# A change to a kernel

A Trainium2 kernel in raw Bass. Each change is traced through the code before it is run; then its result is given, and at the end why.

## The inputs

From the reference program:

~~~python
D_MODEL = 1024
BATCH = 1
SEQ = 1024
DEPTH = 2
GRID_W = 64
CTX_LEN = 256
N_MIXERS = 2
D_RNN = 1024
RG_HEADS = 8
RG_BLOCK = D_RNN // RG_HEADS
RG_CONV = 4
RG_C = 8.0
POOL_WINDOWS = (2, 4, 8, 16)
N_POOL_GROUPS = len(POOL_WINDOWS)
POOL_GROUP = D_MODEL // N_POOL_GROUPS
D_FF = 3 * D_MODEL
FFN_CONV = 3
N_MOD = 6
N_RG_LAYERS = (DEPTH + 1) // 2
N_POOL_LAYERS = DEPTH // 2
EPS = 1e-6
kernel_name = "hybrid_rglru_pool_dit_trunk"
_drawn_inputs = setup_inputs
def setup_inputs(seed: int = 0) -> dict:
    key = jax.random.key(seed)
    ks = iter(jax.random.split(key, 32))
    f32 = jnp.float32
    def nrm(shape, scale):
        return jax.random.normal(next(ks), shape, f32) * scale
    a0 = jax.random.uniform(next(ks), (N_RG_LAYERS, 2, D_RNN), f32, 0.9, 0.999)
    return {
        "x": nrm((BATCH, SEQ, D_MODEL), 1.0),
        "c": nrm((BATCH, D_MODEL), 1.0),
        "ctx": nrm((BATCH, CTX_LEN, D_MODEL), 1.0),
        "c_ctx": nrm((D_MODEL,), 1.0),
        "ada_w": nrm((DEPTH, D_MODEL, N_MOD * D_MODEL), 0.5 * D_MODEL ** -0.5),
        "ada_b": nrm((DEPTH, N_MOD * D_MODEL), 0.01),
        "norm_pre_mix": 1.0 + nrm((DEPTH, D_MODEL), 0.05),
        "norm_post_mix": 1.0 + nrm((DEPTH, D_MODEL), 0.05),
        "norm_pre_ffn": 1.0 + nrm((DEPTH, D_MODEL), 0.05),
        "norm_post_ffn": 1.0 + nrm((DEPTH, D_MODEL), 0.05),
        "rg_w_in": nrm((N_RG_LAYERS, D_MODEL, 2 * D_RNN), D_MODEL ** -0.5),
        "rg_conv_w": nrm((N_RG_LAYERS, RG_CONV, D_RNN), RG_CONV ** -0.5),
        "rg_conv_b": nrm((N_RG_LAYERS, D_RNN), 0.01),
        "rg_gate_a_w": nrm((N_RG_LAYERS, 2, RG_HEADS, RG_BLOCK, RG_BLOCK), RG_BLOCK ** -0.5),
        "rg_gate_a_b": nrm((N_RG_LAYERS, 2, D_RNN), 0.01),
        "rg_gate_x_w": nrm((N_RG_LAYERS, 2, RG_HEADS, RG_BLOCK, RG_BLOCK), RG_BLOCK ** -0.5),
        "rg_gate_x_b": nrm((N_RG_LAYERS, 2, D_RNN), 0.01),
        "rg_lambda": jnp.log(a0) - jnp.log1p(-a0),
        "rg_w_out": nrm((N_RG_LAYERS, D_RNN, D_MODEL), D_RNN ** -0.5),
        "pool_w": nrm((N_POOL_LAYERS, N_POOL_GROUPS, POOL_GROUP, POOL_GROUP), POOL_GROUP ** -0.5),
        "pool_b": nrm((N_POOL_LAYERS, D_MODEL), 0.01),
        "pool_scale": 1.0 + nrm((N_POOL_LAYERS, D_MODEL), 0.1),
        "ffn_w_up": nrm((DEPTH, D_MODEL, 2 * D_FF), D_MODEL ** -0.5),
        "ffn_conv_w": nrm((DEPTH, FFN_CONV, D_FF), FFN_CONV ** -0.5),
        "ffn_conv_b": nrm((DEPTH, D_FF), 0.01),
        "ffn_w_down": nrm((DEPTH, D_FF, D_MODEL), D_FF ** -0.5),
    }
def setup_inputs(seed=0):
    import zlib
    import numpy as np
    out = dict(_drawn_inputs(seed))
    spreads = {}
    factors = {'ctx': 4.244,
     'norm_post_mix': 2.679,
     'norm_post_ffn': 2.917,
     'rg_conv_b': 6.093,
     'rg_gate_a_b': 39.289,
     'rg_gate_x_b': 23.543,
     'pool_b': 8.0,
     'ffn_conv_b': 8.0}
    for name, (base, spread) in spreads.items():
        noise = np.random.default_rng([zlib.crc32(name.encode()), seed]).standard_normal(out[name].shape)
        drawn = base * np.exp(spread * noise) if base else spread * noise
        out[name] = __import__('jax').numpy.asarray(drawn.astype(out[name].dtype))
    for name, factor in factors.items():
        out[name] = (out[name] * factor).astype(out[name].dtype)
    return out
~~~

## The kernel

This version passes the check below. Parts that the changes do not touch are left out, as marked.

~~~python
from contextlib import ExitStack
import concourse.bass as bass
from concourse import mybir
P = 128
D = 1024
T = 1024
NC_ = 256
KT = D // P
HF = 512
NH = 8
FJ = 3 * D // P
GW = 64
# ... lines 13 to 26 left out
BAND_AT = [0]
# ... lines 28 to 30 left out
ADA0 = 16
# ... lines 32 to 34 left out
LINE = 512
FR = LINE / 1024
# ... lines 37 to 40 left out
def build_trunk(nc, xT, ctxT, params, ada, wA, wB, wC, gatew, poolw, poolcnt, ident_in, outT):
    with ExitStack() as top:
        def sb(name, shape, dt=F32, scope=top):
            return scope.enter_context(nc.sbuf_tensor(name, shape, dt))
        def sem(name):
            return top.enter_context(nc.semaphore(name))
        def overlay(*plan):
            with ExitStack() as scope:
                out = []
                for n, item in enumerate(plan):
                    if isinstance(item, tuple):
                        out.append(sb(*item, scope=scope))
                    else:
                        sb(f"gap_{plan[-1][0]}_{n}", [P, int(item * 256)], scope=scope)
            return out
        M = sb("M", [P, LINE // 4 - 32])
        WC_lo, F_lo, F_lo_last = overlay(
            ("WC_lo", [P, D], F32R), ("F_lo", [P, T], F32R), ("F_lo_last", [P, T], F32R))
# ... lines 59 to 65 stand in the diff
        silu_c = sb("silu_c", [P, KT, 2])
        cA = sb("cA", [P, 4, KT])
        cG = sb("cG", [P, 4, KT])
        pbs = sb("pbs", [P, KT])
        dM = sb("dM", [P, 4])
        ident = sb("ident", [P, P])
        ones = sb("ones", [P, P])
        eps = sb("eps", [P, 1])
        rms = sb("rms", [P, KT])
        rstd = sb("rstd", [P, KT])
        rms_c = sb("rms_c", [P, 2])
        rstd_c = sb("rstd_c", [P, 2])
# ... lines 78 to 85 stand in the diff
            ("IB0", [P, TA]), ("IB1", [P, TA]), ("TH0", [P, TA]), ("TH1", [P, TA]), ("gw", [P, 4, P]))
# ... lines 87 to 93 stand in the diff
        T2_raw, = overlay(72, ("T2_raw", [P, KT // 2, HF]))
        T3_raw, = overlay(88, ("T3_raw", [P, KT // 2, HF]))
        T1_raw, = overlay(104, ("T1_raw", [P, KT // 2, HF]))
        Ub, V, F_hi, t1, U2, So_hi, So_lo, E = overlay(
            112, ("Ub", [P, T + 2]), FR - 1 / 32, ("V", [P, T]), ("F_hi", [P, T], F32R), ("t1", [P, HF]), ("U2", [P, HF]),
            ("So_hi", [P, 3 * HF], F32R), ("So_lo", [P, 3 * HF], F32R), ("E", [P, KT, P]))
# ... lines 100 to 111 left out
        OPS = {"11": (W_hi["A"], W_lo["A"], 0), "12": (W_hi["A"], W_lo["A"], HF),
# ... lines 113 to 128 left out
        def ready_at(name, t, first=False):
# ... lines 130 to 142 left out
        OUT = {"11": 2, "12": 3, "S4": 6, "S1": 7, "S2": 2, "S3": 3, "22": 2}
# ... lines 144 to 146 left out
        pool_w, spare = overlay(128 + FR, ("pool_w", [P, 2, D]), ("spare", [P, 2 * D], F32R))
        cc, cnt_row = overlay(145 + FR, ("cc", [P, 3, len(WINDOWS) * KT]), ("cnt_row", [P, P]))
        cnt3, = overlay(120 + FR, ("cnt3", [P, T]))
        cnt = (raw["C"][:], cnt1[:], Ub[:, 0:T], cnt3[:])
        ps = top.enter_context(nc.psum_tensor("ps", [P, 8, 512], F32))
        AB01, AB23, AB45, AB67 = (ps[:, b:b + 2, :] for b in (0, 2, 4, 6))
        par_full, ctx_full, const_full = sem("par_full"), sem("ctx_full"), sem("const_full")
        x_full = [sem(f"x_full{q}") for q in range(4)]
        x1_full = [sem(f"x1_full{q}") for q in range(4)]
        ada_first_full = [sem(f"ada_first_full{q}") for q in range(4)]
        e_full, e1_full = sem("ada_full"), sem("ada_unit1_full")
        raw_full = {s: sem(f"raw_full_{s}") for s in "ABC"}
        w_hi = {s: sem(f"w_hi_{s}") for s in "ABC"}
        w_ready = {s: sem(f"w_ready_{s}") for s in "ABC"}
        made, op_hi, op_ready, op_done = sem("combined"), sem("op_hi"), sem("op_ready"), sem("op_done")
        t_raw, t_hi, t_lo, t4_lo = sem("t_raw"), sem("t_hi"), sem("t_lo"), sem("t4_lo")
# ... lines 163 to 165 left out
        unit_done = {s: sem(f"unit_done_{s}") for s in "AB"}
        extra_done = sem("extra_done")
# ... lines 168 to 174 stand in the diff
        sq_made, sum_even, sum_odd = ([sem(f"{n}{h}") for h in range(2)] for n in ("sq_made", "sum_even", "sum_odd"))
        sum_both, sum_last = ([sem(f"{n}{h}") for h in range(2)] for n in ("sum_both", "sum_last"))
# ... lines 177 to 185 stand in the diff
        extra_full, extra_hi, extra_ready, out0_done = sem("extra_full"), sem("extra_hi"), sem("extra_ready"), sem("out0_done")
        y_scaled, y_evac = sem("y_scaled"), sem("y_evac")
# ... lines 188 to 205 left out
        def col(name, n=0, w=1):
            c = _COLS[name] + n
            return par[:, bass.ds(c, w)]
# ... lines 209 to 239 left out
        def adds_to(q, h, chain, pairs, tree=0):
# ... lines 241 to 253 left out
        def both_to(q, h):
            return trees_to(q, h)
# ... lines 256 to 261 stand in the diff
                return (sq4[:, p % 4] if q == 4 else sq6[:, p]), 0
            if q % 2 == 0 and q:
                return (acc + tuple(S))[p % 4], p // 4 * HF
            return acc[p] if p < 2 else S[p % 2], h * HF
        def square_cols(q, h, p):
            src, at = square_slot(q, h, p)
            return src[:, at:at + HF]
        def ssq_bank(q, h):
            return 2 if q in (3, 7) else 6 + h if q == 4 else 4 + h
        def rb_bank(q, h):
# ... lines 272 to 277 stand in the diff
            eng.wait_ge(x_new[m % 2], 8 * i + 4 * h + m // 2 + 1)
        @block.sync
        def _(sp_):
            def load_raw(s, n):
                if not (isinstance(n, int) and n == 0):
                    sp_.wait_ge(w_ready[s], n)
                if s != "C" and isinstance(n, int) and n >= NH + REPEATED:
                    n -= REPEATED
                sp_.dma_start(raw[s][:], {"A": wA, "B": wB, "C": wC}[s][n]).then_inc(raw_full[s], 16)
# ... lines 287 to 291 left out
            def load_unit(e):
                if isinstance(e, int) and e < 4:
                    sp_.wait_ge(red_made, 4 * NH + (0, 0, 2, 1)[e])
                else:
                    sp_.wait_ge(red_made, 4 * NH + e - 2)
                    if isinstance(e, int) and e == 4:
# ... lines 298 to 330 stand in the diff
                if not last:
                    sp_.wait_ge(gate_done, 4 * hd + 4)
                    sp_.dma_start(gw[:], gatew[hd + 1]).then_inc(gw_full, 16)
                load_raw("B", hd + 2)
# ... lines 335 to 340 left out
            def load_extra(L):
# ... lines 342 to 345 left out
                sp_.dma_start(raw["C"][:], wA[N_STD - REPEATED + FJ * L + 1]).then_inc(extra_full, 16)
# ... lines 347 to 444 left out
        def _(pe):
            def product(s, w_cols, pieces, first=True, last=True):
                for w, part in ((W_hi[s], 0), (W_hi[s], 1), (W_lo[s], 0)):
                    for out, hi, lo in pieces:
                        mm = pe.matmul(out, w[:, w_cols:w_cols + P], (hi, lo)[part],
                                       start=first and w is W_hi[s] and part == 0,
                                       stop=last and w is W_lo[s])
                return mm
            def piece(banks, hi, lo, k, h):
                return banks[:, h], hi[:, k, hs(h)], lo[:, k, hs(h)]
            def ada_direct(out):
                pe.wait_ge(e_full, 32)
                pe.wait_ge(e1_full, 32)
                for i, tile in enumerate((E, E_first)):
                    for k in range(KT):
                        mm = pe.matmul(out[:, i:i + 1], tile[:, k], silu_c[:, k, 0:1], start=k == 0, stop=k == KT - 1)
                mm.then_inc(ada_out, 1)
            def unit(s, n, banks):
                pe.wait_ge(w_ready[s], n + 1)
# ... lines 464 to 487 stand in the diff
                    mm = pe.matmul(out[:, i:i + 1], red[:, i], ones[:, 0:1], start=True, stop=True)
                mm.then_inc(ada_out, 1)
            def column_sums(q, h, src, at, first, last):
                for t in range(4):
                    mm = pe.matmul(ps[:, ssq_bank(q, h), 4 * h + t:4 * h + t + 1], src[:, at + t * P:at + t * P + P],
                                   ones[:, 0:1], start=first and t == 0, stop=last and t == 3)
                if last:
                    mm.then_inc(ssq_done[h], 1)
            def square_sums(q, h):
                last, total = square_slot(q, h, KT - 1), square_slot(q, h, 0)
                kind = form(q, h)
                if kind == "chain":
                    end = chain_end(q, h)
                    if q % 2 == 0:
                        for p in range(end, KT):
                            pe.wait_ge(sq_made[h], 8 * q + p + 1)
                            column_sums(q, h, *square_slot(q, h, p), p == end, False)
                    pe.wait_ge(sum_even[h], evens_to(q + 1, h))
                    column_sums(q, h, *total, q == 1 or end == KT, q != 1 or end == KT)
                    if q == 1 and end < KT:
                        pe.wait_ge(sq_made[h], 8 * q + KT)
                        column_sums(q, h, *last, False, True)
                elif kind == "late":
                    for n in range(4):
                        if n < 2:
                            pe.wait_ge((sum_even, sum_odd)[n][h], (evens_to, odds_to)[n](q + 1, h))
                        else:
                            pe.wait_ge(sq_made[h], 8 * q + n + 5)
                        column_sums(q, h, *square_slot(q, h, n if n < 2 else n + 4), n == 0, n == 3)
                elif kind == "pool":
                    pe.wait_ge(sum_odd[h], odds_to(q + 1, h))
                    column_sums(q, h, *total, True, True)
                elif kind == "tree":
                    pe.wait_ge(sum_last[h], trees_to(q + 1, h))
                    column_sums(q, h, *total, True, True)
                else:
                    pe.wait_ge(acc_copied, 1)
                    column_sums(q, h, *total, True, True)
            def add_squares(q, h, ps_):
                for p in ps_:
                    pe.wait_ge(sq_made[h], 8 * q + p + 1)
                    pe.matmul(ps[:, 5], ident[:], square_cols(q, h, p), start=p == 0, stop=p == KT - 1)\
                        .then_inc(acc_done, 1)
            def spread(q, h):
                pe.wait_ge(rstd_made[h], q + 1)
                for t in range(4):
                    mm = pe.matmul(ps[:, rb_bank(q, h), t * P:t * P + P],
                                   rstd[:, 4 * h + t:4 * h + t + 1].to_broadcast([P, P]), ident[:],
                                   start=True, stop=True)
                mm.then_inc(rb_done[h], 1)
# ... lines 538 to 575 stand in the diff
                    ada_columns(4 * hd, 4, ps[:, 3, 0:4])
                    pe.wait_ge(g_made, hd)
                    unit("B", hd, AB67)
                pe.wait_ge(gw_full, 16 * hd + 16)
                pe.wait_ge(u_made, hd + 1)
                for gi in range(4):
                    if gi == 0:
                        pe.wait_ge(rec_evac, hd + 1)
                    elif gi == 1:
                        pe.wait_ge(ada_added, hd + 1)
# ... lines 586 to 588 left out
                    for out, src in ((ps[:, b, 0:NC_], u[:, 0:NC_]), (ps[:, b + 1], u[:, LAT:LAT + HF]),
                                     (ps[:, b + 2], u[:, LAT + HF:TA])):
                        mm = pe.matmul(out, gw[:, gi], src, start=True, stop=True)
                    mm.then_inc(gate_done, 1)
                if not last:
# ... lines 594 to 596 left out
                    for k in range(KT):
                        pieces = [piece(ps[:, 1:3, :], H_hi, H_lo, k, h) for h in range(2)]
# ... lines 599 to 607 stand in the diff
            head(NH - 1, last=True)
            def wait_gated(h, k):
# ... lines 610 to 613 left out
            for m in range(KT):
# ... lines 615 to 622 left out
                for k in range(KT - 1):
                    if m == 0:
                        wait_gated(0, k)
                    mm = product(s, k * P, [piece(ps[:, m:m + 1], H_hi, H_lo, k, 0)], k == 0, False)
# ... lines 627 to 632 left out
            for m in range(KT):
# ... lines 634 to 636 left out
                for k in range(KT):
# ... lines 638 to 650 left out
                    mm = product(s, k * P, [(ps[:, m % 4], H_hi[:, k, hs(1)], H_lo[:, k, hs(1)])],
# ... lines 652 to 827 left out
            def window_sums(n):
# ... lines 829 to 847 left out
                for i in tiles:
# ... lines 849 to 851 left out
                    for z in (ZT_hi, ZT_lo):
                        split = z is ZT_hi and r0 < covered < r1
                        for a0, a1 in ((r0, covered), (covered, r1)) if split else ((r0, r1),):
                            at = BAND_AT[g] + (a0 - (2 * i - w // 2 + 1)) * GW
                            mm = pe.matmul(out[:, (a0 - 8 * h) * GW:(a1 - 8 * h) * GW], z[:, i, mt * P:mt * P + P],
# ... lines 857 to 861 left out
                for i in own:
                    less_count(ZT_hi, i, start=False, stop=False)
                    mm = less_count(ZT_lo, i, start=False, stop=i == own[-1])
# ... lines 865 to 881 left out
        def _(act):
            A = act.activation
            def round_hi(s, n):
                act.wait_ge(raw_full[s], 16 * n + 16)
                if not (isinstance(n, int) and n == 0):
                    act.wait_ge(unit_done[s], n)
                A(W_hi[s][:], raw[s][:], ACT.Copy).then_inc(w_hi[s], 1)
# ... lines 889 to 894 left out
            def round_op(name, L, j):
                t = step_at(L, j)
                dst, _, at = OPS[name]
# ... lines 898 to 900 left out
                else:
# ... lines 902 to 904 left out
                    if name == "S3":
                        act.wait_ge(made, made_at("S3", t))
# ... lines 907 to 910 left out
                A(dst[:, at:at + HF], src[:, src_at:src_at + HF], ACT.Copy).then_inc(op_hi, 1)
            def square(q, h, p, src, scale=1.0, bias=0.0):
                if q in (1, 2):
                    if h == 1 and p == 0:
                        act.wait_ge(ssq_done[0], q + 1)
                elif q in (4, 6):
                    if h == 1 and p == 0:
                        act.wait_ge(ssq_done[1], q)
# ... lines 919 to 926 stand in the diff
                    act.wait_ge((sum_even, sum_odd)[p % 2][h], (evens_to, odds_to)[p % 2](q, h) + p // 2 - 1)
                A(square_cols(q, h, p), src, ACT.Square, scale=scale, bias=bias).then_inc(sq_made[h], 1)
            def norm_root(q, h):
                act.wait_ge(ssq_done[h], q + 1)
                A(rms[:, 4 * h:4 * h + 4], ps[:, ssq_bank(q, h), 4 * h:4 * h + 4], ACT.Sqrt, scale=1.0 / D,
                  bias=eps[:, 0:1]).then_inc(rms_made[h], 1)
            def fill_h(i, L, ffn_part, h, ks=range(KT)):
                for k in ks:
                    act.wait_ge(x_scaled, 16 * i + 8 * h + k + 1)
                    c = 48 * L + 24 * ffn_part + k
                    if k % 2 == 0:
                        A(H_hi[:, k, hs(h)], Y[:, k, hs(h)], ACT.Identity, bias=M[:, c:c + 1]).then_inc(h_hi, 1)
                    else:
                        A(Y[:, k, hs(h)], Y[:, k, hs(h)], ACT.Identity, bias=M[:, c:c + 1]).then_inc(affine_made, 1)
                        act.wait_ge(affine_made, AFFINE_BASE[i] + 4 * h + k // 2 + 1)
                        A(H_hi[:, k, hs(h)], Y[:, k, hs(h)], ACT.Copy).then_inc(h_hi, 1)
            act.wait_ge(par_full, 16)
            A(silu_c[:], col("cond", 0, 16).rearrange("p (k v) -> p k v", v=2), ACT.Silu).then_inc(silu_done, 1)
            A(sp[:, 0], col("lam", 0, 16), ACT.Abs).then_inc(softplus_step, 1)
            act.wait_ge(softplus_step, 1)
# ... lines 947 to 972 stand in the diff
                A(H_hi[:, k, hs(h)], Y[:, k, hs(h)], ACT.Copy).then_inc(h_hi, 1)
            def head(hd, last=False):
# ... lines 975 to 979 left out
                A(rec[:, 2 + LAT:2 + TA], flat(ps[:, 1:3, :]), ACT.Copy).then_inc(rec_evac, 1)
# ... lines 981 to 1264 left out
        def _(pool):
            TT = pool.tensor_tensor
            def lo_of_unit(s, n):
                pool.wait_ge(w_hi[s], n + 1)
                TT(W_lo[s][:], raw[s][:], W_hi[s][:].bitcast(F32), ALU.subtract).then_inc(w_ready[s], 1)
# ... lines 1270 to 1272 left out
            def lo_of_odd(i, h, ks=range(1, KT, 2)):
                for k in ks:
                    pool.wait_ge(h_hi, H_BASE[FILL[i]] + 8 * h + k + 1)
                    TT(H_lo[:, k, hs(h)], Y[:, k, hs(h)], H_hi[:, k, hs(h)].bitcast(F32), ALU.subtract)\
                        .then_inc(h_ready[1], 1)
            def odd_sum(q, h, p):
# ... lines 1279 to 1281 left out
                to = square_cols(q, h, 1)
# ... lines 1283 to 1302 left out
            def combine(name, L, j):
# ... lines 1304 to 1312 left out
                else:
                    pool.wait_ge(made, made_at(before, t))
                if name != "S3" and not (isinstance(t, int) and t == 1):
                    pool.wait_ge(op_done, done_at(name, t - 1))
                TT(dst, a, b, op).then_inc(made, 1)
            def fill_ffn(L, h):
                if h == 1 - L:
                    pool.wait_ge(ssq_done[1], 2)
# ... lines 1321 to 1323 left out
            pool.memset(ones[:], 1.0).then_inc(memset_done, 1)
            pool.memset(eps[:], EPS).then_inc(memset_done, 1)
            pool.memset(s_exp[:], 0.0).then_inc(memset_done, 1)
            def first_sums(h):
                for p in range(1, KT):
                    pool.wait_ge(sq_made[h], p + 1)
                    if p > 1:
# ... lines 1331 to 1351 stand in the diff
                ms = pool.memset(t, 0.0)
            ms.then_inc(zeros_ready, 1)
            def gated_lo(h, k):
                pool.wait_ge(h_hi, gated_at(h, k))
                TT(H_lo[:, k, hs(h)], Y[:, k, hs(h)], H_hi[:, k, hs(h)].bitcast(F32), ALU.subtract)\
                    .then_inc(gated_pool, 1)
            def head(hd, last=False):
# ... lines 1359 to 1365 left out
                for d in range(1 if last else 2):
                    pool.wait_ge(gate_evac, 4 * hd + 2 * d + 2)
                    TT(IB[d][:], IB[d][:], u[:], ALU.mult).then_inc(iu_made, 1)
# ... lines 1369 to 1400 left out
            def lo_of_op(name, L, j):
                t = step_at(L, j)
                hi, lo, at = OPS[name]
# ... lines 1404 to 1520 left out
        def _(dve):
            TT, STT, TS = dve.tensor_tensor, dve.scalar_tensor_tensor, dve.tensor_scalar
# ... lines 1523 to 1581 left out
            def coefs(i, L, ffn_part):
                a, o = 48 * L + 24 * ffn_part, 8 * L
                STT(cA[:, i], M[:, a + 8:a + 16], 1.0,
                    col(("npre_mix", "npre_ffn")[ffn_part], o, 8), ALU.add, ALU.mult)
# ... lines 1586 to 1591 left out
            def scale_tiles(i, q, h, src, fill=True, ks=range(KT)):
                dve.wait_ge(rb_done[h], q + 1)
                for k in ks:
                    STT(Y[:, k, hs(h)], src[:, k, hs(h)], cA[:, i, k:k + 1], ps[:, rb_bank(q, h)],
                        ALU.mult, ALU.mult).then_inc(x_scaled, 1)
                    if fill and k % 2:
                        e = k - 1
                        c = {0: 0, 1: 24, 3: 72}[i] + e
                        dve.wait_ge(h_hi, H_BASE[FILL[i]] + 8 * h + e + 1)
                        STT(H_lo[:, e, hs(h)], Y[:, e, hs(h)], M[:, c:c + 1], H_hi[:, e, hs(h)].bitcast(F32),
                            ALU.add, ALU.subtract).then_inc(h_ready[0], 1)
# ... lines 1603 to 1625 left out
            dve.reciprocal(sp[:, 6], sp[:, 4]).then_inc(softplus_step, 1)
            TT(sp[:, 3], sp[:, 3], sp[:, 1], ALU.mult).then_inc(softplus_step, 1)
            dve.wait_ge(softplus_step, 10)
            TT(sp[:, 3], sp[:, 3], sp[:, 6], ALU.mult).then_inc(softplus_step, 1)
            TS(sp[:, 7], col("lam", 0, 16), -1.0, 0.0, ALU.mult, ALU.max).then_inc(softplus_step, 1)
            dve.wait_ge(softplus_step, 12)
            TT(sp[:, 3], sp[:, 3], sp[:, 7], ALU.add).then_inc(softplus_step, 1)
            dve.wait_ge(softplus_step, 13)
            dve.wait_ge(memset_done, 3)
# ... lines 1635 to 1685 stand in the diff
                    dve.wait_ge(conv_step, 3 * hd + tap)
                    STT(u[:], rec[:, tap:tap + TA], col("rg_conv_w", tap * NH + hd), u[:], ALU.mult, ALU.add)\
                        .then_inc(conv_step if tap < 3 else u_made, 1)
            def scans(hd, d, iu=iu_made):
                n = 2 * hd + d + 1
                dve.wait_ge(sqrt_made, n)
                STT(TH[d][:], RA[d][:], 1.0, TH[d][:], ALU.add, ALU.mult).then_inc(mult_made, 1)
                dve.wait_ge(mult_made, n)
                dve.wait_ge(iu, n if iu is iu_made else 1)
                TT(IB[d][:], IB[d][:], TH[d][:], ALU.mult).then_inc(b_made, 1)
# ... lines 1696 to 1698 left out
                dve.tensor_tensor_scan(h[0], a[0], b[0], 0.0, ALU.mult, ALU.add).then_inc(scan_ctx, 1)
# ... lines 1700 to 2027 left out
    ada = np.concatenate([out_tiles(a["ada_w"][i]) for i in range(2)])
# ... lines 2029 to 2044 left out
~~~

## The check

Each version is built for the chip and then run in the instruction-level simulator with its race detector on. The run must end, and the outputs must be finite and agree with the reference within bounds. A version can fail by a data race, a semaphore race, a deadlock, NaN or inf, wrong values, a read of memory that it has not written, or a refusal by the build. The simulator fills memory that was never written with NaN and refuses most reads of bytes that still belong to an earlier tile. The race detector takes semaphore waits and drains, with what follows from them, as order. Queue order serves between TensorE's matmuls and transposes, except in the row-tile case below; on another engine it does not order a compute instruction's write after an earlier compute instruction's read, whatever the distance. It also counts as data races, when nothing orders them, two engines on one PSUM bank and 32-partition quadrant, reads included; two matmuls from different row tiles of one tiling mode into one bank and quadrant; and two Pool instructions in which different Q7 cores both read or both write the same 16 partitions, the cores being counted from each operand's start partition. A wait on an engine's compute instruction covers its earlier compute instructions. Most reads of SBUF or PSUM bytes last written under another tensor's name are refused, padding included.

## Change 1, to the kernel above

~~~diff
--- before.py
+++ after.py
@@ -59,7 +59,9 @@
         rawC, S1, rawA = sb("rawC", [P, D]), sb("S1", [P, T]), sb("rawA", [P, D])
         Y = sb("Y", [P, KT, T])
         raw = {"A": rawA, "B": sb("rawB", [P, D]), "C": rawC}
-        W_hi = {s: sb(f"W{s}_hi", [P, D], F32R) for s in "ABC"}
+        W_hi = {s: sb(f"W{s}_hi", [P, D], F32R) for s in "AB"}
+        W_hi["C"], = overlay(("WC_hi", [P, D], F32R))
+        sq0 = sb("sq0", [P, T])
         W_lo = {"A": sb("WA_lo", [P, D], F32R), "B": sb("WB_lo", [P, D], F32R), "C": WC_lo}
         S = [sb("S0", [P, T]), S1]
         par = sb("par", [P, NPAR])
@@ -78,8 +80,8 @@
         s_tanh = sb("s_tanh", [P, 2 * NH])
         s_exp = sb("s_exp", [P, 2 * NH])
         H_hi, H_lo = overlay(("H_hi", [P, KT, T], F32R), ("H_lo", [P, KT, T], F32R))
-        ada_first, ctx_x, ctx_sq, diag_c = overlay(
-            ("ada_first", [P, ADA0, D]), ("ctx_x", [P, KT, NC_]), ("ctx_sq", [P, KT, NC_]), ("diag_c", [P, 2, P]))
+        ctx_x, ctx_sq = overlay(64, ("ctx_x", [P, KT, NC_]), ("ctx_sq", [P, KT, NC_]))
+        ada_first, = overlay(96 + FR, ("ada_first", [P, 3, 4, D]))
         rec, u, RA0, Hc_hi, Hc_lo, RA1, IB0, IB1, TH0, TH1, gw = overlay(
             64, ("rec", [P, TA + 3]), ("u", [P, TA]), ("RA0", [P, TA]), 1.25,
             ("Hc_hi", [P, KT, NC_], F32R), ("Hc_lo", [P, KT, NC_], F32R), ("RA1", [P, TA]),
@@ -87,7 +89,7 @@
         RA, IB, TH = (RA0, RA1), (IB0, IB1), (TH0, TH1)
         quad, red = overlay(128 + FR, ("quad", [P, 4, D]), ("red", [P, 4, P]))
         sp, Mc, cAc = overlay(144 + FR, ("sp", [P, 8, 2 * NH]), ("Mc", [P, ADA0]), ("cAc", [P, KT]))
-        ada_part, = overlay(132, ("ada_part", [P, 2, 10, P]))
+        ada_part, ada_row = overlay(56, ("ada_part", [P, 2, 4, P]), 2, ("ada_row", [P, 4 * P]))
         X, = overlay(64, ("X", [P, KT, T]))
         T2_hi, T2_lo, T3_hi, T3_lo, T1_hi, T1_lo = overlay(
             64, *((f"T{n}_{part}", [P, KT // 2, HF], F32R) for n in (2, 3, 1) for part in ("hi", "lo")))
@@ -168,7 +170,8 @@
         gw_full, gate_done, gate_evac = sem("gw_full"), sem("gate_done"), sem("gate_evac")
         memset_done, zeros_ready = sem("memset_done"), sem("zeros_ready")
         silu_done, softplus_step, lam_ready = sem("silu_done"), sem("softplus_step"), sem("lam_ready")
-        part_step = sem("ada_part_step")
+        part_step, rows_done, rows_copied = sem("ada_part_step"), sem("ada_rows_done"), sem("ada_rows_copied")
+        ada_cols, first_added, first_coef = sem("ada_first_cols"), sem("ada_first_added"), sem("ada_first_coef")
         quad_full, quad_step = sem("ada_quad_full"), sem("ada_quad_step")
         e_mul, red_made = sem("ada_mul"), sem("ada_red_made")
         ada_out, ada_added, coef_ready = sem("ada_out"), sem("ada_added"), sem("coef_ready")
@@ -177,9 +180,8 @@
         acc_done, acc_copied = sem("acc_done"), sem("acc_copied")
         ssq_done, rms_made = ([sem(f"{n}{h}") for h in range(2)] for n in ("ssq_done", "rms_made"))
         rstd_made, rb_done = ([sem(f"{n}{h}") for h in range(2)] for n in ("rstd_made", "rb_done"))
-        csq_made, cssq_done, crms_made = sem("ctx_sq_made"), sem("ctx_ssq_done"), sem("ctx_rms_made")
-        crstd_made, cdiag_made, crb_done = sem("ctx_rstd_made"), sem("ctx_diag_made"), sem("ctx_rb_done")
-        cscaled, caffine, chi, hc_ready = sem("ctx_scaled"), sem("ctx_affine"), sem("ctx_hi"), sem("ctx_h_ready")
+        csq_made, ctx_norm_step = sem("ctx_sq_made"), sem("ctx_norm_step")
+        caffine, chi, hc_ready = sem("ctx_affine"), sem("ctx_hi"), sem("ctx_h_ready")
         x_scaled, affine_made, h_hi = sem("x_scaled"), sem("affine_made"), sem("h_hi")
         h_ready = (sem("h_ready_even"), sem("h_ready_odd"))
         gated_dve, gated_pool = sem("gated_ready_dve"), sem("gated_ready_pool")
@@ -256,6 +258,8 @@
         def trees_to(q, h):
             return sum(form(n, h) == "tree" for n in range(q))
         def square_slot(q, h, p):
+            if q == 0:
+                return (rawC, sq0, S[0], S[1])[p % 4], p // 4 * HF
             if q in (1, 2):
                 return (sq1, sq2)[q - 1][:, p], 0
             if q in (4, 6) and h == 0:
@@ -272,6 +276,13 @@
             if q == 0:
                 return 4 + h
             return 3 if q in (3, 7) and h == 0 else 6 + h
+        def first_units_of(g):
+            return (2 * g, 2 * g + 1, KT + 2 * g, KT + 2 * g + 1)
+        def wait_coef(eng, g):
+            if g < 3:
+                eng.wait_ge(first_coef, g + 1)
+            else:
+                eng.wait_ge(coef_ready, 1)
         def wait_h(eng, fill, h, k):
             eng.wait_ge(h_ready[k % 2], 8 * (fill // 2) + 4 * h + k // 2 + 1)
         def wait_new(eng, i, h, m):
@@ -298,33 +309,38 @@
                         sp_.wait_ge(ada_out, NH + 3)
                 dst, full = (E_first, e1_full) if isinstance(e, int) and e in (1, 3) else (E, e_full)
                 sp_.dma_start(dst[:], ada[48 + e].rearrange("p (k m) -> p k m", k=KT)).then_inc(full, 16)
-            def load_first(q):
-                sp_.dma_start(ada_first[:, 4 * q:4 * q + 4], ada[4 * q:4 * q + 4].rearrange("u p c -> p u c"))\
-                   .then_inc(ada_first_full[q], 16)
+            def load_first(g):
+                for half in range(2):
+                    u = KT * half + 2 * g
+                    sp_.dma_start(ada_first[:, g % 3, 2 * half:2 * half + 2], ada[u:u + 2].rearrange("u p c -> p u c"))\
+                       .then_inc(ada_first_full[g], 16)
             def load_x(q, dst, full):
                 sp_.dma_start(dst[:, 2 * q:2 * q + 2], xT[:, 2 * q:2 * q + 2]).then_inc(full[q], 16)
             def load_x_half(h, full):
                 for q in range(4):
                     sp_.dma_start(Y[:, 2 * q:2 * q + 2, hs(h)], xT[:, 2 * q:2 * q + 2, hs(h)]).then_inc(full[q], 16)
             sp_.dma_start(par[:], params).then_inc(par_full, 16)
+            sp_.dma_start(ident[:], ident_in).then_inc(const_full, 16)
+            load_first(0)
+            load_x_half(0, x_full)
+            load_first(1)
+            load_raw("A", 0)
+            load_raw("B", 0)
             sp_.dma_start(ctx_x[:], ctxT).then_inc(ctx_full, 16)
-            load_first(0)
-            load_first(1)
-            sp_.dma_start(ident[:], ident_in).then_inc(const_full, 16)
-            load_x_half(0, x_full)
             load_first(2)
+            sp_.wait_ge(rows_done, 1)
             load_first(3)
-            load_raw("A", 0)
             load_x_half(1, x1_full)
-            load_raw("B", 0)
+            sp_.wait_ge(rows_done, 2)
             sp_.dma_start(gw[:], gatew[0]).then_inc(gw_full, 16)
             load_raw("A", 1)
             load_raw("B", 1)
+            sp_.wait_ge(ssq_done[1], 1)
             last_rows = rawC[:].rearrange("p (i s c) -> p s i c", s=2, c=P)
             for half, w in ((0, wA), (1, wB)):
                 sp_.dma_start(last_rows[:, half], w[NH:NH + 4, :, D - P:D].rearrange("i p c -> p i c"))\
                    .then_inc(extra_full, 16)
-            sp_.wait_ge(ada_out, 1)
+            sp_.wait_ge(part_step, 16)
             load_quad(0)
             def head_loads(hd, last=False):
                 load_raw("A", hd + 2)
@@ -464,24 +480,19 @@
                 for k in range(KT):
                     mm = product(s, k * P, [piece(banks, H_hi, H_lo, k, h) for h in range(2)], k == 0, k == KT - 1)
                 mm.then_inc(unit_done[s], 1)
-            def first_units(h, context):
-                units = (("A", ps[:, 1:3, :]), ("B", AB67))
-                order = [(u, k) for k in range(KT) for u in units]
-                if h:
-                    order = [(u, k) for u in units for k in range(KT)]
-                for (s, banks), k in order:
-                    if k == 0:
+            def first_pieces(h, order):
+                banks = {"A": ps[:, 1:3, :], "B": AB67}
+                for s, k in order:
+                    if h == 0 and k == 0:
                         pe.wait_ge(w_ready[s], 1)
                     wait_h(pe, 0, h, k)
-                    if (h, s, k) == (0, "A", 4):
-                        spread(0, 1)
-                    mm = product(s, k * P, [piece(banks, H_hi, H_lo, k, h)], k == 0, k == KT - 1)
+                    mm = product(s, k * P, [piece(banks[s], H_hi, H_lo, k, h)], k == 0, k == KT - 1)
                     if h and k == KT - 1:
-                        if s == "A":
-                            pe.wait_ge(hc_ready, 1)
-                            for j in range(KT):
-                                mm = product(s, j * P, [(context, Hc_hi[:, j], Hc_lo[:, j])], j == 0, j == KT - 1)
                         mm.then_inc(unit_done[s], 1)
+            def first_context(context):
+                for k in range(KT):
+                    pe.wait_ge(hc_ready, k // 2 + 1)
+                    product("A", k * P, [(context, Hc_hi[:, k], Hc_lo[:, k])], k == 0, k == KT - 1)
             def ada_columns(n_red, n, out):
                 pe.wait_ge(red_made, n_red)
                 for i in range(n):
@@ -538,38 +549,67 @@
             def norm(q, h):
                 square_sums(q, h)
                 spread(q, h)
-            def ada_tile(n):
-                for k in range(KT):
-                    pe.matmul(ps[:, 2, 2 * n:2 * n + 2], ada_first[:, n, k * P:k * P + P], silu_c[:, k],
-                              start=k == 0, stop=k == KT - 1)
-            def part_columns(steps, first, n, at):
-                pe.wait_ge(part_step, steps)
-                for i in range(n):
+            def ada_rows(g, ks, units=slice(0, 4)):
+                n = units.stop - units.start
+                out = ps[0:2, 0, units.start * P:units.stop * P].rearrange("v (u m) -> v u m", u=n)
+                for k in ks:
+                    mm = pe.matmul(out, silu_c[:, k], ada_first[:, g % 3, units, k * P:k * P + P],
+                                   start=k == 0, stop=k == KT - 1)
+                if units.stop == 4 and KT - 1 in ks:
+                    mm.then_inc(rows_done, 1)
+            def row_columns(g, copied, made):
+                pe.wait_ge(rows_copied, copied)
+                for i, u in enumerate(first_units_of(g)):
+                    mm = pe.matmul(ps[:, 3, 2 * u:2 * u + 2], ada_row[0:2, i * P:i * P + P], ident[0:2, 0:2],
+                                   start=True, stop=True)
+                mm.then_inc(made, 1)
+            def part_columns(g):
+                pe.wait_ge(part_step, 16)
+                for i, u in enumerate(first_units_of(g)):
                     for v in range(2):
-                        c = 2 * (first + i) + v
-                        mm = pe.matmul(ps[:, 2, c:c + 1], ada_part[:, v, at + i], ones[:, 0:1], start=True, stop=True)
-                return mm
+                        c = 2 * u + v
+                        mm = pe.matmul(ps[:, 3, c:c + 1], ada_part[:, v, i], ones[:, 0:1], start=True, stop=True)
+                mm.then_inc(ada_cols, 1)
+            def pairs(ks):
+                return [(s, k) for k in ks for s in "AB"]
             pe.wait_ge(memset_done, 3)
             pe.wait_ge(silu_done, 1)
-            pe.wait_ge(ada_first_full[0], 16)
-            ada_tile(0)
-            pe.wait_ge(csq_made, 2)
+            for half in range(2):
+                pe.wait_ge(ada_first_full[0], 16 * half + 16)
+                ada_rows(0, range(KT), slice(2 * half, 2 * half + 2))
+            pe.wait_ge(const_full, 16)
+            row_columns(0, 1, ada_cols)
+            square_sums(0, 0)
+            pe.wait_ge(ada_first_full[1], 32)
+            ada_rows(1, range(3))
+            spread(0, 0)
+            ada_rows(1, range(3, KT))
+            first_pieces(0, pairs((0,)))
+            row_columns(1, 2, ada_cols)
+            first_pieces(0, pairs((1,)))
+            pe.wait_ge(csq_made, 4)
             for t in range(2):
-                mm = pe.matmul(ps[:, 0, t:t + 1], diag_c[:, t], ones[:, 0:1], start=True, stop=True)
-            mm.then_inc(cssq_done, 1)
-            for n in range(1, 4):
-                ada_tile(n)
-            pe.wait_ge(cdiag_made, 1)
-            pe.matmul(ps[:, 3, 0:NC_], ones[:], diag_c[:], start=True, stop=True).then_inc(crb_done, 1)
-            part_columns(16, 4, 4, 0)
-            square_sums(0, 0)
-            pe.wait_ge(ada_first_full[2], 16)
-            ada_tile(8)
-            ada_tile(9)
-            part_columns(32, 10, 2, 4)
-            spread(0, 0)
-            part_columns(48, 12, 4, 6).then_inc(ada_out, 1)
+                mm = pe.matmul(ps[:, 3, 32 + t:33 + t], ctx_sq[:, 0, t * P:t * P + P], ones[:, 0:1],
+                               start=True, stop=True)
+            mm.then_inc(ctx_norm_step, 1)
+            pe.wait_ge(ada_first_full[3], 32)
+            ada_rows(3, range(4))
+            pe.wait_ge(ctx_norm_step, 3)
+            for t in range(2):
+                mm = pe.matmul(ps[:, 3, NC_ + t * P:NC_ + t * P + P], rstd_c[:, t:t + 1].to_broadcast([P, P]), ident[:],
+                               start=True, stop=True)
+            mm.then_inc(ctx_norm_step, 1)
+            first_pieces(0, pairs((2, 3)))
+            ada_rows(3, range(4, KT))
+            part_columns(2)
+            row_columns(3, 3, ada_out)
+            first_pieces(0, pairs((4, 5)))
             square_sums(0, 1)
+            first_pieces(0, pairs((6, 7)))
+            spread(0, 1)
+            first_context(ps[:, 0, 0:NC_])
+            first_pieces(1, pairs(range(5)))
+            first_pieces(1, [(s, k) for s in "AB" for k in range(5, KT)])
             def head(hd, last=False):
                 if not (isinstance(hd, int) and hd == 0):
                     pe.wait_ge(gate_evac, 4 * hd)
@@ -599,9 +639,6 @@
                         pieces.append((ps[:, 0, 0:NC_], Hc_hi[:, k], Hc_lo[:, k]))
                         mm = product(s, k * P, pieces, k == 0, k == KT - 1)
                     mm.then_inc(unit_done[s], 1)
-            pe.wait_ge(ada_added, 1)
-            for h in range(2):
-                first_units(h, ps[:, 0, 0:NC_])
             head(0)
             with pe.Fori(1, NH - 1) as hd:
                 head(hd)
@@ -919,8 +956,8 @@
                     if (q, h) == (4, 0) and p > 3:
                         act.wait_ge(acc_done, p - 3)
                 elif q == 0:
-                    if p >= 4:
-                        act.wait_ge(sum_odd[h], p - 2)
+                    if h == 1 and p == 0:
+                        act.wait_ge(ssq_done[0], 1)
                 elif p < 2:
                     act.wait_ge(ssq_done[1], q)
                 elif p >= 4:
@@ -947,26 +984,45 @@
             A(sp[:, 1], sp[:, 0], ACT.Exp, scale=-1.0).then_inc(softplus_step, 1)
             act.wait_ge(softplus_step, 3)
             A(sp[:, 3], sp[:, 2], ACT.Ln).then_inc(softplus_step, 1)
-            act.wait_ge(ctx_full, 16)
-            A(ctx_sq[:], ctx_x[:], ACT.Square).then_inc(csq_made, 1)
-            act.wait_ge(memset_done, 3)
-            act.wait_ge(cssq_done, 1)
-            A(rms_c[:], ps[:, 0, 0:2], ACT.Sqrt, scale=1.0 / D, bias=eps[:, 0:1]).then_inc(crms_made, 1)
+            def copy_rows(n):
+                act.wait_ge(rows_done, n)
+                A(ada_row[0:2, :], ps[0:2, 0, :], ACT.Copy).then_inc(rows_copied, 1)
+            def context_pair(g):
+                wait_coef(act, g)
+                for k in (2 * g, 2 * g + 1):
+                    A(ctx_x[:, k], ctx_x[:, k], ACT.Identity, scale=cAc[:, k:k + 1], bias=Mc[:, k:k + 1])\
+                        .then_inc(caffine, 1)
+                act.wait_ge(caffine, 2 * g + 2)
+                A(Hc_hi[:, 2 * g:2 * g + 2], ctx_x[:, 2 * g:2 * g + 2], ACT.Copy).then_inc(chi, 1)
             for m in range(KT):
                 act.wait_ge(x_full[m // 2], 16)
                 square(0, 0, m, Y[:, m, hs(0)])
+                if m == 5:
+                    copy_rows(1)
+            act.preload_act_table(ACT.Sqrt)
+            act.wait_ge(memset_done, 3)
             norm_root(0, 0)
             round_hi("A", 0)
+            round_hi("B", 0)
+            fill_h(0, 0, 0, 0, (0, 1))
+            act.wait_ge(ctx_full, 16)
+            A(ctx_sq[:], ctx_x[:], ACT.Square).then_inc(csq_made, 1)
+            copy_rows(2)
+            fill_h(0, 0, 0, 0, (2, 3))
+            act.wait_ge(ctx_norm_step, 1)
+            A(rms_c[:], ps[:, 3, 32:34], ACT.Sqrt, scale=1.0 / D, bias=eps[:, 0:1]).then_inc(ctx_norm_step, 1)
             for m in range(KT):
                 act.wait_ge(x1_full[m // 2], 16)
                 square(0, 1, m, Y[:, m, hs(1)])
-            round_hi("B", 0)
-            act.wait_ge(coef_ready, 1)
-            fill_h(0, 0, 0, 0, (0, 1))
+            copy_rows(3)
+            act.wait_ge(ctx_norm_step, 5)
+            context_pair(0)
+            context_pair(1)
+            fill_h(0, 0, 0, 0, (4, 5))
             norm_root(0, 1)
-            fill_h(0, 0, 0, 0, range(2, KT))
-            act.wait_ge(caffine, KT)
-            A(Hc_hi[:], ctx_x[:], ACT.Copy).then_inc(chi, 1)
+            context_pair(2)
+            fill_h(0, 0, 0, 0, (6, 7))
+            context_pair(3)
             fill_h(0, 0, 0, 1)
             def gated_hi(h, k):
                 act.wait_ge(gy_made, k + 1)
@@ -1331,21 +1387,26 @@
                         pool.wait_ge(sum_odd[h], p - 1)
                     to = square_cols(0, h, 0)
                     TT(to, to, square_cols(0, h, p), ALU.add).then_inc(sum_odd[h], 1)
-            first_sums(0)
+            def context_lo(g):
+                pool.wait_ge(chi, g + 1)
+                TT(Hc_lo[:, 2 * g:2 * g + 2], ctx_x[:, 2 * g:2 * g + 2], Hc_hi[:, 2 * g:2 * g + 2].bitcast(F32),
+                   ALU.subtract).then_inc(hc_ready, 1)
             lo_of_unit("A", 0)
+            lo_of_unit("B", 0)
+            lo_of_odd(0, 0, (1,))
+            for n, half in enumerate((4, 2, 1)):
+                pool.wait_ge(csq_made, n + 1)
+                TT(ctx_sq[:, 0:half], ctx_sq[:, 0:half], ctx_sq[:, half:2 * half], ALU.add).then_inc(csq_made, 1)
+            lo_of_odd(0, 0, (3,))
             first_sums(1)
-            lo_of_unit("B", 0)
-            pool.wait_ge(coef_ready, 1)
-            pool.wait_ge(cscaled, 1)
-            for k in range(KT):
-                pool.tensor_scalar(ctx_x[:, k], ctx_x[:, k], cAc[:, k:k + 1], Mc[:, k:k + 1], ALU.mult, ALU.add)\
-                    .then_inc(caffine, 1)
-                if k % 2:
-                    lo_of_odd(0, 0, (k,))
-            pool.wait_ge(chi, 1)
-            TT(Hc_lo[:], ctx_x[:], Hc_hi[:].bitcast(F32), ALU.subtract).then_inc(hc_ready, 1)
+            context_lo(0)
+            context_lo(1)
+            lo_of_odd(0, 0, (5,))
+            context_lo(2)
+            lo_of_odd(0, 0, (7,))
+            context_lo(3)
             lo_of_odd(0, 1)
-            pool.wait_ge(hc_ready, 1)
+            pool.wait_ge(hc_ready, 4)
             pool.wait_ge(rb_done[1], 1)
             for t in (rec[:, 0:2], rec[:, 2 + NC_:2 + LAT], rec[:, 2 + TA:3 + TA],
                       *(b[:, NC_:LAT] for b in (*RA, *IB))):
@@ -1635,51 +1696,65 @@
             TS(s_tanh[:], sp[:, 3], 0.5 * RG_C, None, ALU.mult)
             TS(s_exp[:], sp[:, 3], -RG_C, None, ALU.mult).then_inc(lam_ready, 1)
             TT(pbs[:], col("pool_b", 0, 8), col("pool_scale", 0, 8), ALU.mult)
-            dve.wait_ge(csq_made, 1)
-            dve.tensor_reduce(diag_c[:].rearrange("p t c -> p (t c)"), ctx_sq[:].rearrange("p k t -> p t k"),
-                              mybir.AxisListType.X, ALU.add).then_inc(csq_made, 1)
-            def context_diagonal():
-                dve.wait_ge(const_full, 16)
-                dve.wait_ge(crms_made, 1)
-                dve.reciprocal(rstd_c[:], rms_c[:]).then_inc(crstd_made, 1)
-                dve.wait_ge(crstd_made, 1)
-                TT(diag_c[:], ident[:].unsqueeze(1).to_broadcast([P, 2, P]),
-                   rstd_c[:].unsqueeze(2).to_broadcast([P, 2, P]), ALU.mult).then_inc(cdiag_made, 1)
-            dve.wait_ge(silu_done, 1)
-            def ada_parts(first, n, at, step):
-                dve.wait_ge(ada_first_full[first // 4], 16)
-                for k in range(KT):
-                    if step == 4:
-                        context_diagonal()
+            def first_coefs(g):
+                if g < 3:
+                    dve.wait_ge(ada_cols, g + 1)
+                else:
+                    dve.wait_ge(ada_out, 1)
+                def of(t):
+                    return t.rearrange("p (s k) -> p s k", s=2)[:, :, 2 * g:2 * g + 2]
+                made = ps[:, 3, 0:2 * ADA0].rearrange("p (m v) -> p v m", v=2)
+                bias = of(col("ada_b", 0, ADA0))
+                TT(of(M[:, 0:ADA0]), of(made[:, 0]), bias, ALU.add)
+                TT(of(Mc[:]), of(made[:, 1]), bias, ALU.add).then_inc(first_added, 1)
+                dve.wait_ge(first_added, g + 1)
+                at = slice(KT + 2 * g, KT + 2 * g + 2)
+                norm = col("npre_mix", 2 * g, 2)
+                scaled = STT(cA[:, 0, 2 * g:2 * g + 2], M[:, at], 1.0, norm, ALU.add, ALU.mult)
+                if g == 3:
+                    scaled.then_inc(ada_added, 1)
+                STT(cAc[:, 2 * g:2 * g + 2], Mc[:, at], 1.0, norm, ALU.add, ALU.mult)\
+                    .then_inc(first_coef if g < 3 else coef_ready, 1)
+                wait_coef(dve, g)
+            def ada_parts(ks):
+                dve.wait_ge(ada_first_full[2], 32)
+                for k in ks:
                     for v in range(2):
-                        rows, s_k = ada_first[:, first:first + n, k * P:k * P + P], silu_c[:, k, v:v + 1]
-                        total = ps[:, (1, 7)[v], 0:n * P].rearrange("p (u m) -> p u m", u=n)
+                        step = 2 * k + v
+                        rows, s_k = ada_first[:, 2, :, k * P:k * P + P], silu_c[:, k, v:v + 1]
+                        total = ps[:, (2, 7)[v]].rearrange("p (u m) -> p u m", u=4)
                         if step > 1:
                             dve.wait_ge(part_step, step - 1)
                         if k == 0:
                             TS(total, rows, s_k, None, ALU.mult).then_inc(part_step, 1)
                         else:
-                            STT(total if k < KT - 1 else ada_part[:, v, at:at + n], rows, s_k, total,
+                            STT(total if k < KT - 1 else ada_part[:, v], rows, s_k, total,
                                 ALU.mult, ALU.add).then_inc(part_step, 1)
-                        step += 1
-            ada_parts(4, 4, 0, 0)
-            ada_parts(10, 2, 4, 16)
+            dve.wait_ge(silu_done, 1)
+            for p in range(1, KT):
+                dve.wait_ge(sq_made[0], p + 1)
+                if p > 1:
+                    dve.wait_ge(sum_odd[0], p - 1)
+                to = square_cols(0, 0, 0)
+                TT(to, to, square_cols(0, 0, p), ALU.add).then_inc(sum_odd[0], 1)
+            first_coefs(0)
             norm_scale(0, 0)
-            ada_parts(12, 4, 6, 32)
-            dve.wait_ge(crb_done, 1)
-            TT(ctx_x[:], ctx_x[:], ps[:, 3, 0:NC_].unsqueeze(1).to_broadcast([P, KT, NC_]), ALU.mult)\
-                .then_inc(cscaled, 1)
-            dve.wait_ge(ada_out, 1)
-            first = ps[:, 2, 0:2 * ADA0].rearrange("p (m v) -> p m v", v=2)
-            TT(M[:, 0:ADA0], first[:, :, 0], col("ada_b", 0, ADA0), ALU.add)
-            TT(Mc[:], first[:, :, 1], col("ada_b", 0, ADA0), ALU.add).then_inc(ada_added, 1)
-            dve.wait_ge(ada_added, 1)
-            coefs(0, 0, 0)
-            STT(cAc[:], Mc[:, 8:16], 1.0, col("npre_mix", 0, 8), ALU.add, ALU.mult).then_inc(coef_ready, 1)
-            dve.wait_ge(coef_ready, 1)
-            scale_tiles(0, 0, 0, Y, ks=range(4))
+            scale_tiles(0, 0, 0, Y, ks=(0, 1))
+            ada_parts(range(2))
+            first_coefs(1)
+            scale_tiles(0, 0, 0, Y, ks=(2, 3))
+            ada_parts(range(2, 5))
+            dve.wait_ge(ctx_norm_step, 2)
+            dve.reciprocal(rstd_c[:], rms_c[:]).then_inc(ctx_norm_step, 1)
+            ada_parts(range(5, KT))
+            dve.wait_ge(ctx_norm_step, 4)
+            TT(ctx_x[:], ctx_x[:], ps[:, 3, NC_:2 * NC_].unsqueeze(1).to_broadcast([P, KT, NC_]), ALU.mult)\
+                .then_inc(ctx_norm_step, 1)
+            first_coefs(2)
+            scale_tiles(0, 0, 0, Y, ks=(4, 5))
+            first_coefs(3)
             norm_scale(0, 1)
-            scale_tiles(0, 0, 0, Y, ks=range(4, KT))
+            scale_tiles(0, 0, 0, Y, ks=(6, 7))
             scale_tiles(0, 0, 1, Y)
             def convolve(hd):
                 for tap in range(1, 4):
~~~

### Trace

1. The hunks in order, without judgement.
 - Lines 59: `W_hi["C"]` becomes an overlay and `sq0` is allocated over the same base.
 - Lines 78, 87: `ctx_x`/`ctx_sq` at 64 KiB, `ada_first` at 96.5 KiB with three slots, `ada_part`/`ada_row` at 56 KiB.
 - Lines 168, 177: semaphores `rows_done`, `rows_copied`, `ada_cols`, `first_added`, `first_coef` and `ctx_norm_step` are new; several context ones go.
 - Lines 256, 272: `square_slot` for q = 0 rotates over rawC, sq0, S0, S1; `first_units_of` and `wait_coef` are new.
 - SP loads: `load_first` issues two DMAs on one semaphore, and the order and waits change.
 - PE: `first_pieces`, `first_context`, `ada_rows`, `row_columns`, `part_columns` and a new prologue, on banks 0 to 7.
 - ACT: row copies, context affine, a table preload, a new order.
 - Pool: context tree, `context_lo`, weight lows first.
 - DVE: `first_coefs`, `ada_parts` on banks 2 and 7, square sums, context scaling.

2. Memory plan. `ada_first` holds three slots of 16 KiB: 96.5 to 112.5, 112.5 to 128.5 and 128.5 to 144.5. `quad` starts at 128 + FR = 128.5, which is slot 2. Can `load_quad(0)` overwrite slot 2 early? Its wait is `sp_.wait_ge(part_step, 16)`, and step 16 is the last read of slot 2 by `ada_parts` (k = 7, v = 1). Closed by that line. Slot 0 is reloaded for g = 3 after `sp_.wait_ge(rows_done, 1)`, so after group 0's matmuls. `gw` lies near 121 KiB, in slot 1, and waits for `rows_done` 2. These close.

3. `ada_part` covers 56 to 60 KiB and `ada_row` 62 to 64 KiB, inside `H_lo` k = 6 and the second half of k = 7. DVE first writes `H_lo` k = 6 in `ks=(6, 7)`, after `first_coefs(3)`, which waits `ada_out`. That follows `part_columns(2)` and `row_columns(3, 3, ada_out)` on PE. Closed.

4. `sq0` shares bytes with `WC_hi`; `rawC` is now a square buffer and is loaded by SP after `sp_.wait_ge(ssq_done[1], 1)`. The second half's squares begin after `act.wait_ge(ssq_done[0], 1)`, when PE has read the first total. Closed.

5. `ctx_norm_step` runs PE 1, ACT 2, DVE 3, PE 4, DVE 5, and each step waits for the one before it. `csq_made` is ACT 1, then Pool 2, 3, 4, each after `pool.wait_ge(csq_made, n + 1)`. Both counts have a single meaning.

6. Bank 0: `ada_rows(0)` writes, ACT copies after `rows_done` 1, and PE waits `rows_copied` 1 in `row_columns(0, 1, ada_cols)` before `ada_rows(1, ...)`. Groups 1 and 3 do likewise, and `first_context` comes after `rows_copied` 3. The copy into `ada_row` for group 1 needs `rows_done` 2, which on PE follows `row_columns(0)`. Closed.

7. Banks 2 and 7: DVE partial totals end by `part_step` 16; PE's `first_pieces(1, ...)` follows `part_columns(2)` with `pe.wait_ge(part_step, 16)`. For h = 0 the pieces use banks 1 and 6. Closed.

8. The loads of `ada_first`. `load_first(0)` runs twice through
 `sp_.dma_start(ada_first[:, g % 3, 2 * half:2 * half + 2], ...)` with `.then_inc(ada_first_full[g], 16)`, and no wait lies between. Both DMAs, units 0 and 1 then units 8 and 9, are in flight on one semaphore. PE does
 `pe.wait_ge(ada_first_full[0], 16 * half + 16)` for half 0, hence `>= 16`, then reads units 0:2 of slot 0. Does 16 identify the first DMA? The Trainium skill's DMA page says that each DMA's 16 is made up by up to 16 engines finishing independently, that completion is not FIFO per issuing engine, and that two in-flight DMAs on one semaphore let a wait pass before the first has landed. The second DMA's increments can meet this wait. It is a wait that different increments can meet. Nothing printed between the two `dma_start` lines orders them. The other groups wait 32: `ada_first_full[1]`, `[2]` and `[3]`, which takes both. Only the half-0 wait of group 0 is ambiguous. The kernel's other paired loads keep a semaphore each, such as `E` with `e_full` and `E_first` with `e1_full`.

9. Bank 3. `row_columns(1, 2, ada_cols)` raises `ada_cols` to 2, and DVE's `first_coefs(1)` then reads `ps[:, 3, 0:32]`. PE next runs `first_pieces(0, pairs((1,)))`, waiting `h_ready[1] >= 1` from Pool, then `pe.wait_ge(csq_made, 4)`, then writes `ps[:, 3, 32 + t:33 + t]`, the same bank on all quadrants. Do these waits cover DVE's read?
 - Pool's `lo_of_odd(0, 0, (1,))` goes back to ACT's `fill_h(..., (0, 1))`, which needs `x_scaled` 2, from DVE's `scale_tiles(ks=(0, 1))`.
 - On DVE that precedes `ada_parts(range(2))` and `first_coefs(1)`.
 - `csq_made` 4 comes from Pool after ACT's `ctx_sq`, also placed before `fill_h(..., (2, 3))`.
 - So no wait reaches back to `first_coefs(1)`, and DVE may still be reading bank 3 while PE writes it. The PSUM page states that different addresses in one bank and quadrant still collide.
 This is a second fault, a data race.

10. Neighbours on bank 3. `row_columns(1)` itself is safe from `first_coefs(0)`: `first_pieces(0, pairs((0,)))` waits `h_ready[0] >= 1`, which DVE raises after that read. ACT's root on columns 32:34 is after `fill_h(..., (2, 3))`, which needs `x_scaled` 4, made after `first_coefs(1)`. The rstd spread waits `ctx_norm_step` 3, also after it. Only the context sums are unordered.

11. Operands: `ada_rows` has a stationary operand of 2 columns and an output of 2 partitions by at most 512 columns, one bank. `row_columns` contracts over partitions 0:2 with both operands starting at 0. The second half's `start=True` clears bits only; the first half's data stays. Pool touches no PSUM. Legal.

12. Weighing. The wait of step 8 is nearly the first thing PE does, long before the bank 3 access of step 9. It is ambiguous however the engines are timed, since both DMAs are issued back to back. If the detector took DMAs of one queue as ordered, the bank 3 race would be next. The forecast is a semaphore race on `ada_first_full[0]`, with a data race as the second possibility.

Verdict before the run: it fails with a semaphore race (chance of passing: 6 in 100).

### Result

The version failed with a semaphore race.

~~~text
SemaphoreRace: PE (I-450) waits for semaphore $111 ada_first_full0 >= 16, which can be met by SP (I-54) (incremented it to 16) and also by SP (I-55) (incremented it to 32): on hardware the wait may pass after either.
~~~

## Trying a fix

Step 8 found this: PE I-450 is the half-0 wait on ada_first_full[0] for 16, and I-54 and I-55 are load_first(0)'s two DMAs. The repair here counts both, hence 32. Bank 3 needs waits for DVE's reads too: step 9's, and those around part_columns(2).

~~~diff
--- before.py
+++ after.py
@@ -576,5 +576,5 @@
             pe.wait_ge(silu_done, 1)
             for half in range(2):
-                pe.wait_ge(ada_first_full[0], 16 * half + 16)
+                pe.wait_ge(ada_first_full[0], 32)
                 ada_rows(0, range(KT), slice(2 * half, 2 * half + 2))
             pe.wait_ge(const_full, 16)
@@ -589,4 +589,5 @@
             first_pieces(0, pairs((1,)))
             pe.wait_ge(csq_made, 4)
+            pe.wait_ge(first_added, 2)
             for t in range(2):
                 mm = pe.matmul(ps[:, 3, 32 + t:33 + t], ctx_sq[:, 0, t * P:t * P + P], ones[:, 0:1],
@@ -602,5 +603,7 @@
             first_pieces(0, pairs((2, 3)))
             ada_rows(3, range(4, KT))
+            pe.wait_ge(ctx_norm_step, 5)
             part_columns(2)
+            pe.wait_ge(first_added, 3)
             row_columns(3, 3, ada_out)
             first_pieces(0, pairs((4, 5)))
~~~

Only both DMAs together reach 32. first_added 2 puts first_coefs(1) before the context sums, ctx_norm_step 5 puts the context scaling before part_columns(2), and first_added 3 puts first_coefs(2) before row_columns(3). Each awaited DVE step depends only on PE work issued earlier, so no cycle appears. Left-out lines may still hide a race over reused SBUF bytes or the gate banks, which is the main risk. Chance of passing: 80 in 100.

The patched version passed the check.

The run confirms that the build, the race detector and the values accept the four waits together; none was tested alone, and the patched version was not run on a chip. The patch cures the fault but gives up group 0's early start on half 0; a semaphore per half would keep it. The forecast's "depends only on PE work issued earlier" is too narrow: `ctx_norm_step` 2 comes from ACT, and `scale_tiles` waits for ACT's `h_hi`.

## Why change 1 failed

The rule comes from the message and from the Trainium skill's DMA page: a wait must name one set of increments, and two DMAs in flight on one semaphore can fill each other's count. The kernel before the change loaded four units in one DMA per semaphore and waited 16.

A chip is exposed too. The page says that such a mixed count was seen to leave data stale, so `ada_rows` could read units 0:2 of slot 0 before they land. That harm was not run.

The trace in hindsight. Step 8 decided it, by the true cause. Its remark that the kernel's other paired loads keep a semaphore each is false: the two `last_rows` loads share `extra_full`.

Step 10 is false: "Only the context sums are unordered". At least two more bank 3 pairs are unordered in the failing code. `row_columns(3, 3, ada_out)` writes while DVE's `first_coefs(2)` may read, since PE waits only for `rows_copied` 3 there. `part_columns(2)` waits for `part_step` 16, yet the DVE multiply of `ctx_x` reads `ps[:, 3, NC_:2 * NC_]` after that step.

Step 9's race holds by the code but was not shown by a run: the check stopped earlier, and the patched version already orders all three pairs. The result settles step 12's doubt for this wait: the increments of these two DMAs of one SP queue do not count as ordered.

To carry over. When one load is split into two DMAs that keep a single semaphore, check every wait below the combined count: while both DMAs may be in flight, a wait for 16 of 32 does not show that either half has landed whole. Such a wait is sound if the second DMA is ordered after it, or after the first DMA's increments.
